# Pre-norm tiles interleaved with the lead projection unit, one lead routine shared by FFN and mixer, GpSimd elementwise work moved to Vector

A Trainium2 kernel in Tile, reviewed for correctness before it was run.

## The reference

~~~python
import jax, jax.numpy as jnp
from jax import lax
import numpy as np
D_MODEL = 1024
BATCH = 1
SEQ = 512
DEPTH = 2
HEAD_DIM = 64
ROPE_THETA = 10000.0
EPS = 1e-6
DIL_GROUPS = ((128, 1), (512, 4), (2048, 16))
DIL_HEADS_PER_GROUP = D_MODEL // 256
DIL_HEADS = len(DIL_GROUPS) * DIL_HEADS_PER_GROUP
DIL_WIDTH = DIL_HEADS * HEAD_DIM
DIL_OUT_WIDTH = DIL_HEADS_PER_GROUP * HEAD_DIM
CONV_CH = D_MODEL // 2
CONV_WIDTH = 31
DIFF_HEADS = D_MODEL // 256
DIFF_WIDTH = DIFF_HEADS * 2 * HEAD_DIM
ATTN_BLOCK = 128
D_FF = ((8 * D_MODEL // 3 + 127) // 128) * 128
N_BRANCH = 3
IN_SPLIT_SIZES = (DIL_WIDTH, DIL_WIDTH, DIL_WIDTH, DIFF_WIDTH, DIFF_WIDTH, DIFF_WIDTH,
                  2 * CONV_CH, N_BRANCH * D_MODEL)
IN_WIDTH = sum(IN_SPLIT_SIZES)
kernel_name = 'hybrid_gated_dilated_conv_diffattn_macaron'
def _rmsnorm(x, g):
    xf = x.astype(jnp.float32)
    y = xf * lax.rsqrt(jnp.mean(xf * xf, axis=-1, keepdims=True) + EPS)
    return (y * g.astype(jnp.float32)).astype(x.dtype)
def _layernorm(x, g, b):
    xf = x.astype(jnp.float32)
    mu = jnp.mean(xf, axis=-1, keepdims=True)
    var = jnp.mean(jnp.square(xf - mu), axis=-1, keepdims=True)
    y = (xf - mu) * lax.rsqrt(var + EPS)
    return (y * g.astype(jnp.float32) + b.astype(jnp.float32)).astype(x.dtype)
def _swiglu(h, wg, wu, wd):
    return (jax.nn.silu(h @ wg) * (h @ wu)) @ wd
def _rope_tables(seq, dim):
    inv = ROPE_THETA ** (-jnp.arange(0, dim, 2, dtype=jnp.float32) / dim)
    ang = jnp.arange(seq, dtype=jnp.float32)[:, None] * inv[None, :]
    return jnp.cos(ang), jnp.sin(ang)
def _apply_rope(x, cos, sin):
    x1, x2 = jnp.split(x.astype(jnp.float32), 2, axis=-1)
    c, s = cos[:, None, :], sin[:, None, :]
    return jnp.concatenate([x1 * c - x2 * s, x2 * c + x1 * s], axis=-1).astype(x.dtype)
def _banded_window_attention(q, k, v, back):
    n, length, h, hd = q.shape
    blk = back
    nb = -(-length // blk)
    pad = nb * blk - length
    padw = ((0, 0), (0, pad), (0, 0), (0, 0))
    q, k, v = (jnp.pad(t, padw) for t in (q, k, v))
    qb = q.reshape(n, nb, blk, h, hd)
    kb = k.reshape(n, nb, blk, h, hd)
    vb = v.reshape(n, nb, blk, h, hd)
    prev = lambda t: jnp.pad(t, ((0, 0), (1, 0), (0, 0), (0, 0), (0, 0)))[:, :nb]
    kc = jnp.concatenate([prev(kb), kb], axis=2)
    vc = jnp.concatenate([prev(vb), vb], axis=2)
    s = jnp.einsum('nbqhd,nbkhd->nbhqk', qb, kc,
                   preferred_element_type=jnp.float32) * (hd ** -0.5)
    qpos = jnp.arange(blk)[:, None] + blk
    kpos = jnp.arange(2 * blk)[None, :]
    rel = qpos - kpos
    band = (rel >= 0) & (rel <= back)
    has_prev = (jnp.arange(nb) > 0)[:, None, None] | (kpos >= blk)[None]
    mask = band[None] & has_prev
    s = jnp.where(mask[None, :, None], s, -jnp.inf)
    m = jnp.max(s, axis=-1, keepdims=True)
    p = jnp.exp(s - m)
    denom = jnp.sum(p, axis=-1)
    o = jnp.einsum('nbhqk,nbkhd->nbqhd', p, vc.astype(jnp.float32))
    o = o / jnp.moveaxis(denom, 2, 3)[..., None]
    lse = jnp.moveaxis(m[..., 0] + jnp.log(denom), 2, 3)
    o = o.reshape(n, nb * blk, h, hd)[:, :length]
    lse = lse.reshape(n, nb * blk, h)[:, :length]
    return o, lse
def _dilated_group(q, k, v, window, dilation):
    b, s, h, hd = q.shape
    sub_len = s // dilation
    def split_phase(t):
        return t.reshape(b, sub_len, dilation, h, hd).transpose(0, 2, 1, 3, 4).reshape(
            b * dilation, sub_len, h, hd)
    o, lse = _banded_window_attention(split_phase(q), split_phase(k), split_phase(v),
                                      window // dilation)
    o = o.reshape(b, dilation, sub_len, h, hd).transpose(0, 2, 1, 3, 4).reshape(b, s, h, hd)
    lse = lse.reshape(b, dilation, sub_len, h).transpose(0, 2, 1, 3).reshape(b, s, h)
    return o, lse
def _dilated_attention(q, k, v):
    b, s = q.shape[:2]
    outs, lses = [], []
    for g, (window, dilation) in enumerate(DIL_GROUPS):
        hs = slice(g * DIL_HEADS_PER_GROUP, (g + 1) * DIL_HEADS_PER_GROUP)
        o, lse = _dilated_group(q[:, :, hs], k[:, :, hs], v[:, :, hs], window, dilation)
        outs.append(o)
        lses.append(lse)
    wts = jax.nn.softmax(jnp.stack(lses, axis=0), axis=0)
    o = jnp.sum(wts[..., None] * jnp.stack(outs, axis=0), axis=0)
    return o.reshape(b, s, DIL_OUT_WIDTH)
def _conformer_conv(u, conv_w, conv_b, norm_g, norm_b):
    a, gt = jnp.split(u, 2, axis=-1)
    z = a * jax.nn.sigmoid(gt)
    zp = jnp.pad(z, ((0, 0), (CONV_WIDTH - 1, 0), (0, 0)))
    y = lax.conv_general_dilated(zp, conv_w[:, None, :], window_strides=(1,), padding='VALID',
                                 dimension_numbers=('NWC', 'WIO', 'NWC'),
                                 feature_group_count=CONV_CH) + conv_b
    return jax.nn.silu(_layernorm(y, norm_g, norm_b))
def _lambda_init(layer):
    return 0.8 - 0.6 * float(np.exp(-0.3 * layer))
def _diff_attention(q, k, v, lam, subln_g, lambda_init):
    b, s = q.shape[:2]
    scale = HEAD_DIM ** -0.5
    outs = []
    for i in range(s // ATTN_BLOCK):
        lo, hi = i * ATTN_BLOCK, (i + 1) * ATTN_BLOCK
        sc = jnp.einsum('bqhcd,bkhcd->bhcqk', q[:, lo:hi], k[:, :hi],
                        preferred_element_type=jnp.float32) * scale
        causal = (lo + jnp.arange(ATTN_BLOCK))[:, None] >= jnp.arange(hi)[None, :]
        p = jax.nn.softmax(jnp.where(causal, sc, -jnp.inf), axis=-1)
        a = p[:, :, 0] - lam * p[:, :, 1]
        outs.append(jnp.einsum('bhqk,bkhe->bqhe', a, v[:, :hi].astype(jnp.float32)))
    o = jnp.concatenate(outs, axis=1)
    o = _rmsnorm(o, subln_g) * (1.0 - lambda_init)
    return o.reshape(b, s, DIFF_WIDTH)
def setup_inputs(seed: int = 0) -> dict:
    key = jax.random.key(seed)
    ks = iter(jax.random.split(key, 32))
    nrm = lambda shape, scale: scale * jax.random.normal(next(ks), shape, jnp.float32)
    gain = lambda shape: 1.0 + nrm(shape, 0.02)
    L = DEPTH
    return {
        'x': nrm((BATCH, SEQ, D_MODEL), 1.0),
        'ffn1_norm_pre': gain((L, D_MODEL)),
        'ffn1_norm_post': gain((L, D_MODEL)),
        'ffn1_w_gate': nrm((L, D_MODEL, D_FF), D_MODEL ** -0.5),
        'ffn1_w_up': nrm((L, D_MODEL, D_FF), D_MODEL ** -0.5),
        'ffn1_w_down': nrm((L, D_FF, D_MODEL), D_FF ** -0.5),
        'mix_norm_pre': gain((L, D_MODEL)),
        'mix_norm_post': gain((L, D_MODEL)),
        'w_in': nrm((L, D_MODEL, IN_WIDTH), D_MODEL ** -0.5),
        'b_gate': nrm((L, N_BRANCH * D_MODEL), 0.1),
        'conv_w': nrm((L, CONV_WIDTH, CONV_CH), CONV_WIDTH ** -0.5),
        'conv_b': nrm((L, CONV_CH), 0.02),
        'conv_norm_g': gain((L, CONV_CH)),
        'conv_norm_b': nrm((L, CONV_CH), 0.02),
        'lambda_q1': nrm((L, HEAD_DIM), 0.1),
        'lambda_k1': nrm((L, HEAD_DIM), 0.1),
        'lambda_q2': nrm((L, HEAD_DIM), 0.1),
        'lambda_k2': nrm((L, HEAD_DIM), 0.1),
        'diff_subln': gain((L, 2 * HEAD_DIM)),
        'w_proj_a': nrm((L, DIL_OUT_WIDTH, D_MODEL), DIL_OUT_WIDTH ** -0.5),
        'w_proj_b': nrm((L, CONV_CH, D_MODEL), CONV_CH ** -0.5),
        'w_proj_c': nrm((L, DIFF_WIDTH, D_MODEL), DIFF_WIDTH ** -0.5),
        'w_out': nrm((L, D_MODEL, D_MODEL), D_MODEL ** -0.5),
        'ffn2_norm_pre': gain((L, D_MODEL)),
        'ffn2_norm_post': gain((L, D_MODEL)),
        'ffn2_w_gate': nrm((L, D_MODEL, D_FF), D_MODEL ** -0.5),
        'ffn2_w_up': nrm((L, D_MODEL, D_FF), D_MODEL ** -0.5),
        'ffn2_w_down': nrm((L, D_FF, D_MODEL), D_FF ** -0.5),
    }
def reference(x, ffn1_norm_pre, ffn1_norm_post, ffn1_w_gate, ffn1_w_up, ffn1_w_down,
              mix_norm_pre, mix_norm_post, w_in, b_gate, conv_w, conv_b, conv_norm_g, conv_norm_b,
              lambda_q1, lambda_k1, lambda_q2, lambda_k2, diff_subln,
              w_proj_a, w_proj_b, w_proj_c, w_out,
              ffn2_norm_pre, ffn2_norm_post, ffn2_w_gate, ffn2_w_up, ffn2_w_down):
    b, s, _ = x.shape
    cos, sin = _rope_tables(s, HEAD_DIM)
    offsets = [int(o) for o in np.cumsum(IN_SPLIT_SIZES)[:-1]]
    f32 = jnp.float32
    for l in range(DEPTH):
        h = _rmsnorm(x, ffn1_norm_pre[l])
        x = x + 0.5 * _rmsnorm(_swiglu(h, ffn1_w_gate[l], ffn1_w_up[l], ffn1_w_down[l]),
                               ffn1_norm_post[l])
        h = _rmsnorm(x, mix_norm_pre[l])
        proj = h @ w_in[l]
        qa, ka, va, qc, kc, vc, conv_in, gate_pre = jnp.split(proj, offsets, axis=-1)
        qa = _apply_rope(qa.reshape(b, s, DIL_HEADS, HEAD_DIM), cos, sin)
        ka = _apply_rope(ka.reshape(b, s, DIL_HEADS, HEAD_DIM), cos, sin)
        va = va.reshape(b, s, DIL_HEADS, HEAD_DIM)
        oa = _dilated_attention(qa, ka, va).astype(x.dtype)
        ob = _conformer_conv(conv_in, conv_w[l], conv_b[l], conv_norm_g[l], conv_norm_b[l])
        lam_init = _lambda_init(l)
        lam = (jnp.exp(jnp.sum(lambda_q1[l].astype(f32) * lambda_k1[l].astype(f32)))
               - jnp.exp(jnp.sum(lambda_q2[l].astype(f32) * lambda_k2[l].astype(f32)))
               + lam_init)
        qc = _apply_rope(qc.reshape(b, s, 2 * DIFF_HEADS, HEAD_DIM), cos, sin).reshape(
            b, s, DIFF_HEADS, 2, HEAD_DIM)
        kc = _apply_rope(kc.reshape(b, s, 2 * DIFF_HEADS, HEAD_DIM), cos, sin).reshape(
            b, s, DIFF_HEADS, 2, HEAD_DIM)
        vc = vc.reshape(b, s, DIFF_HEADS, 2 * HEAD_DIM)
        oc = _diff_attention(qc, kc, vc, lam, diff_subln[l], lam_init).astype(x.dtype)
        ya = oa @ w_proj_a[l]
        yb = ob @ w_proj_b[l]
        yc = oc @ w_proj_c[l]
        gates = jax.nn.sigmoid(gate_pre + b_gate[l]).reshape(b, s, N_BRANCH, D_MODEL)
        merged = gates[:, :, 0] * ya + gates[:, :, 1] * yb + gates[:, :, 2] * yc
        x = x + _rmsnorm(merged @ w_out[l], mix_norm_post[l])
        h = _rmsnorm(x, ffn2_norm_pre[l])
        x = x + 0.5 * _rmsnorm(_swiglu(h, ffn2_w_gate[l], ffn2_w_up[l], ffn2_w_down[l]),
                               ffn2_norm_post[l])
    return x
_drawn_inputs = setup_inputs
def setup_inputs(seed=0):
    import zlib
    import numpy as np
    out = dict(_drawn_inputs(seed))
    spreads = {}
    factors = {'ffn1_norm_post': 3.378,
     'mix_norm_post': 2.727,
     'conv_norm_g': 10.805,
     'conv_norm_b': 3.861,
     'diff_subln': 10.222,
     'ffn2_norm_pre': 4.348,
     'ffn2_norm_post': 17.835}
    for name, (base, spread) in spreads.items():
        noise = np.random.default_rng([zlib.crc32(name.encode()), seed]).standard_normal(out[name].shape)
        drawn = base * np.exp(spread * noise) if base else spread * noise
        out[name] = __import__('jax').numpy.asarray(drawn.astype(out[name].dtype))
    for name, factor in factors.items():
        out[name] = (out[name] * factor).astype(out[name].dtype)
    return out
~~~

## The kernel before

This version passed the check below.

Parts that the change does not touch are left out, as marked.

~~~python
from contextlib import ExitStack
from itertools import chain
import numpy as np
import concourse.bass as bass
import concourse.tile as tile
from concourse import mybir
from concourse._compat import with_exitstack
F32 = mybir.dt.float32
F32R = mybir.dt.float32r
BF16 = mybir.dt.bfloat16
AF = mybir.ActivationFunctionType
ALU = mybir.AluOpType
AX = mybir.AxisListType
PSUM = bass.MemoryType.PSUM
P = 128
T = 512
NT = 4
D = 1024
KD = 8
L = 2
FF = 2816
NF = 22
HD = 64
CW = 31
NCH = 4
EPS = 1e-6
BIG = 1e30
QC0, KC0, VC0, CV0, GT0 = 2304, 2816, 3328, 3840, 4864
QA0, KA0, VA0 = 0, 768, 1536
TAIL = 8
HLB = 4
FUSE = False
ZRB = 6
PRE_UP = 60
CST = [("ident", 128), ("cos", 512), ("sin", 512), ("mc", 512), ("m0", 256), ("m12", 256)]
CST_W = sum(w for _, w in CST)
PPL = CW * NCH + 24 + 3 * NCH + 1
# ... lines 38 to 40 left out
def kernel_body(ctx: ExitStack, tc: tile.TileContext, a, out):
    nc = tc.nc
    V, S, G, PE, SY = nc.vector, nc.scalar, nc.gpsimd, nc.tensor, nc.sync
    def bc(t):
        return t.bitcast(F32)
    per = ctx.enter_context(tc.tile_pool(name="per", bufs=1))
    wp = ctx.enter_context(tc.tile_pool(name="wp", bufs=2))
    sp = ctx.enter_context(tc.tile_pool(name="sp", bufs=2))
    psum = ctx.enter_context(tc.tile_pool(name="psum", bufs=1, space=PSUM))
    BANKS = {"pm": 3, "ps": 2, "pt": 2, "po": 1}
    def bank(tag, shape=(P, T)):
        return psum.tile(list(shape), F32, tag=tag, name=tag, bufs=BANKS[tag])
    dram = ctx.enter_context(tc.tile_pool(name="dram", bufs=1, space=bass.MemoryType.DRAM))
    xs = []
    xpool = []
    def x_in(src, between=None):
        cm = tc.tile_pool(name="xp", bufs=1, reuse_waits="tile")
        xp = cm.__enter__()
        xpool.append(cm)
        for t in range(NT):
            xt = xp.tile([P, D], F32, name=f"x{t}", tag=f"x{t}")
            SY.dma_start(xt, src[t * P:(t + 1) * P, :])
            xs.append(xt)
            if between is not None:
                between(t)
    def x_out(dst):
        for t in range(NT):
            for c in (slice(0, T), slice(T, D)):
                SY.dma_start(dst[t * P:(t + 1) * P, c], xs[t][:, c])
        xs.clear()
        xpool.pop().__exit__(None, None, None)
    junk = [per.tile([P, T], BF16, name=f"junk{i}", tag=f"junk{i}") for i in range(2)]
    ident = per.tile([P, P], F32, name="ident")
    eps = per.tile([P, 2], F32, name="eps")
    V.memset(eps[:, 0:1], EPS)
    nlam = per.tile([P, L], F32, name="nlam")
    lams = per.tile([P, L, 2], F32, name="lams")
    per.tile([P, 8], F32, name="pad")
    sp.tile([P, 16], F32, tag="pad", name="pad", bufs=1)
    ctx.enter_context(tc.tile_pool(name="edge", bufs=1, side="right")).tile([P, 56], F32, name="pad")
    def lambdas():
        lamv = wp.tile([P, L, 4, HD], F32, tag="raw", name="lamv", bufs=2)
        lam_src = a["lam"]
        SY.dma_start(lamv.rearrange("p l n d -> p (l n d)"),
                     bass.AP(tensor=lam_src.tensor, offset=lam_src.offset, ap=[[0, P], [1, L * 4 * HD]]))
        lamp = wp.tile([P, L, 2, HD], F32, tag="raw", name="lamp", bufs=2)
        V.tensor_mul(lamp, lamv[:, :, 0::2, :], lamv[:, :, 1::2, :])
# ... lines 88 to 94 left out
    def split(raw, into=None):
        if into is None:
            hi = wp.tile(list(raw.shape), F32R, tag="hi", name="hi", bufs=HLB)
            lo = wp.tile(list(raw.shape), F32R, tag="lo", name="lo", bufs=HLB)
        else:
            hi, lo = into
        S.activation(hi, raw, AF.Copy)
        last = V.tensor_sub(lo, raw, bc(hi))
        for _ in range(min(pace[0], len(tapq))):
            tapq.pop(0)(last)
        return hi, lo
    def load(src, k, n):
        raw = wp.tile([P, k, n], F32, tag="raw", name="raw", bufs=2)
        SY.dma_start(raw, src.rearrange("(k p) n -> p k n", p=P))
        return raw
    def col_chunks(src, c0, c1, step=256):
        for c in range(c0, c1, step):
            raw = load(src[:, c:c + step], KD, step)
            for s in range(0, step, P):
                yield c + s, split(raw[:, :, s:s + P])
    def mm3(ps, sh, sl, mh, ml, first, last, check=True):
        PE.matmul(ps, sl, mh, start=first, stop=False, skip_group_check=not check)
        PE.matmul(ps, sh, mh, start=False, stop=False, skip_group_check=not check)
        PE.matmul(ps, sh, ml, start=False, stop=last, skip_group_check=not check)
    def proj_group(chunks, hh, hl):
        ps = [bank("pm") for _ in chunks]
        for p_, (wh, wl) in zip(ps, chunks):
            for k in range(KD):
                mm3(p_, wh[:, k, :], wl[:, k, :], hh[:, k, :], hl[:, k, :], k == 0, k == KD - 1)
        return ps
    def lead_unit(wg, wu, hb, raws=None):
        if raws is None:
            raws = [load(w[:, 0:2 * P], KD, 2 * P) for w in (wg, wu)]
        wts = {(f, j): split(raws[j][:, :, f * P:(f + 1) * P]) for f in range(2) for j in range(2)}
        H = T // 2
        whole = [bank("pm") for _ in range(2)]
        parts = [bank("pt") for _ in range(2)]
        for s in range(2):
            c = slice(s * H, (s + 1) * H)
            outs = [(whole[0], c, s == 0), (whole[1], c, s == 0),
                    (parts[s], slice(0, H), True), (parts[s], slice(H, T), False)]
            for (f, j), (z, d, first) in zip(((0, 0), (0, 1), (1, 0), (1, 1)), outs):
                for k in range(KD):
                    wh, wl = (w[:, k, :] for w in wts[f, j])
                    m = hb[:, :, k, c]
                    PE.matmul(z[:, d], wl, m[:, 0, :], start=first and k == 0, stop=False, skip_group_check=True)
                    if FUSE:
                        o = z.rearrange("p (a n) -> p a n", n=H)[:, d.start // H:d.start // H + 1, :]
                        PE.matmul(o.to_broadcast([P, 2, H]), wh, m, start=False, stop=k == KD - 1,
                                  skip_group_check=True)
                    else:
                        PE.matmul(z[:, d], wh, m[:, 0, :], start=False, stop=False, skip_group_check=True)
                        PE.matmul(z[:, d], wh, m[:, 1, :], start=False, stop=k == KD - 1, skip_group_check=True)
        return [[(slice(0, T), *whole)],
                [(slice(s * H, (s + 1) * H), parts[s][:, 0:H], parts[s][:, H:T]) for s in range(2)]]
    def proj_lead(w, c0, c1, hh, hl, spare, raws=None):
        if raws is None:
            raws = [load(w[j][:, c:c + 256], KD, 256) for j, c in ((0, c0), (1, c1))]
        wts = {}
        for f in range(2):
            for j in range(2):
                raw = raws[j][:, :, f * P:(f + 1) * P]
                if (f, j) != (1, 1):
                    wh, wl = split(raw)
                    wts[f, j] = [(wh[:, k, :], wl[:, k, :]) for k in range(KD)]
                else:
                    wts[f, j] = []
                    for s in range(0, KD, 4):
                        pair_ = [z.rearrange("p (k n) -> p k n", n=P) for z in spare()]
                        wh, wl = split(raw[:, s:s + 4, :], pair_)
                        wts[f, j] += [(wh[:, k, :], wl[:, k, :]) for k in range(4)]
        H = T // 2
        whole = [bank("pm") for _ in range(2)]
        parts = []
        for s in range(2):
            c = slice(s * H, (s + 1) * H)
            two = bank(("pm", "po")[s])
            parts.append(two)
            outs = [whole[0][:, c], whole[1][:, c], two[:, 0:H], two[:, H:T]]
            for (f, j), o in zip(((0, 0), (0, 1), (1, 0), (1, 1)), outs):
                for k in range(KD):
                    wh, wl = wts[f, j][k]
                    mm3(o, wh, wl, hh[:, k, c], hl[:, k, c], k == 0, k == KD - 1, check=False)
        yield [(slice(0, T), whole[0], whole[1])]
        yield [(slice(s * H, (s + 1) * H), parts[s][:, 0:H], parts[s][:, H:T]) for s in range(2)]
    def bcast_row(row):
        g = sp.tile([P, D], F32, tag="gain", name="gain", bufs=2)
        SY.dma_start(g, bass.AP(tensor=row.tensor, offset=row.offset, ap=[[0, P], [1, D]]))
        return g
    def rstd(ms, tag, bias=None, scale=1.0):
        n = ms.shape[1]
        r = sp.tile([P, n], F32, tag="rstd" + tag, name="rstd", bufs=4 if n == 1 else 1)
        S.activation(r, ms, AF.Sqrt, bias=eps[:, 0:1] if bias is None else bias, scale=scale)
        V.reciprocal(r, r)
        return r
    def partial(ms, scale):
        V.tensor_scalar(ms, ms, scale, scale * EPS, op0=ALU.mult, op1=ALU.add)
    def sumsq(src, acc, which):
        S.activation(junk[which][:, 0:src.shape[1]], src, AF.Square, scale=1.0 / 32.0, accum_out=acc)
    def prenorm(row, g=None):
        first = g is not None
        if g is None:
            g = bcast_row(row)
        hb = per.tile([P, 2, KD, T], F32R, tag="hb", name="hb")
        hh, hl = hb[:, 0], hb[:, 1]
        with tc.high_priority(offset=PRE_UP):
            prenorm_tiles(g, hh, hl, first)
        return hb
    def prenorm_tiles(g, hh, hl, first):
        for t in range(NT):
            h = [sp.tile([P, T], F32, tag="h", name="h", bufs=4) for _ in range(2)]
            ms = [sp.tile([P, 1], F32, tag="mspre", name="ms", bufs=4) for _ in range(2)]
            for j in range(2):
                if not first:
                    G.tensor_mul(h[j], xs[t][:, j * T:(j + 1) * T], g[:, j * T:(j + 1) * T])
                sumsq(xs[t][:, j * T:(j + 1) * T], ms[j], 1)
            partial(ms[0], 1.0)
            r = rstd(ms[1], "pre", ms[0])
            for j in range(2):
                if first:
                    c = slice(j * T, (j + 1) * T)
                    V.scalar_tensor_tensor(h[j], xs[t][:, c], r, g[:, c], op0=ALU.mult, op1=ALU.mult)
                else:
                    V.tensor_scalar_mul(h[j], h[j], r)
                pt = bank(("pt", "ps")[j], (P, 4, P))
                for k in range(4):
                    PE.transpose(pt[:, k, :], h[j][:, k * P:(k + 1) * P], ident)
                dh = hh[:, 4 * j:4 * j + 4, t * P:(t + 1) * P]
                S.activation(dh, pt, AF.Copy)
                V.tensor_sub(hl[:, 4 * j:4 * j + 4, t * P:(t + 1) * P], pt, bc(dh))
    def proj_out(K, stat, ntail, slots, w, row, half_step):
        g = bcast_row(row)
        ss = [[sp.tile([P, 1], F32, tag="ss", name="ss", bufs=8) for _ in range(2)] for _ in range(NT)]
        yg = []
        for half in range(2):
            ps = [bank(b_) for b_ in (("pm", "pm", "pm", "ps") if half == 0 else ("pt", "ps", "pt", "po"))]
            c0 = half * T
            tail = K - (2 if half == 0 else ntail)
            parts, pairs = {}, {}
            for k0 in range(0, K, 4):
                kn = min(4, K - k0)
                raw = load(w[k0 * P:(k0 + kn) * P, c0:c0 + T], kn, T)
                for s in range(0, kn, 2):
                    k = k0 + s
                    for u in range(2):
                        pairs[k + u] = stat(k + u)
                    if slots is None or half == 0 or k < tail:
                        wh, wl = split(raw[:, s:s + 2, :])
                        for u in range(2):
                            parts[k + u] = (wh[:, u, :], wl[:, u, :])
                    else:
                        for u in range(2):
                            parts[k + u] = split(raw[:, s + u, :], slots[k + u - tail]())
                ops = [(k, t) for k in range(k0, min(k0 + kn, tail)) for t in range(NT)]
                if k0 + kn == K:
                    ops += [(k, t) for t in range(NT) for k in range(tail, K)]
                for k, t in ops:
                    sh, sl = pairs[k]
                    wh, wl = parts[k]
                    mm3(ps[t], sh[:, t * P:(t + 1) * P], sl[:, t * P:(t + 1) * P], wh, wl, k == 0, k == K - 1)
            for t in range(NT):
                sumsq(ps[t], ss[t][half], 0)
                if half == 0:
                    y = sp.tile([P, T], F32, tag="t2k", name="yg", bufs=5)
                    yg.append(y)
                else:
                    y = ps[t]
                V.tensor_mul(y, ps[t], g[:, c0:c0 + T])
                if half == 0:
                    partial(ss[t][0], 4.0 if half_step else 1.0)
                else:
                    r = rstd(ss[t][1], "post", ss[t][0], 4.0 if half_step else 1.0)
                    V.scalar_tensor_tensor(xs[t][:, 0:T], yg[t], r, xs[t][:, 0:T], op0=ALU.mult, op1=ALU.add)
                    V.scalar_tensor_tensor(xs[t][:, T:D], y, r, xs[t][:, T:D], op0=ALU.mult, op1=ALU.add)
    def product(dst, sw, mv, start):
        for f in range(2):
            for k in range(4):
                c = slice(f * P, (f + 1) * P)
                sh, sl = sw[0][:, k, c], sw[1][:, k, c]
                m = mv[:, :, k, :]
                PE.matmul(dst[:, f, :], sl, m[:, 0, :], start=start and f == 0 and k == 0, stop=False, skip_group_check=True)
                if FUSE:
                    PE.matmul(dst[:, f:f + 1, :].to_broadcast([P, 2, T // 2]), sh, m, start=False, stop=k == 3,
                              skip_group_check=True)
                else:
                    PE.matmul(dst[:, f, :], sh, m[:, 0, :], start=False, stop=False, skip_group_check=True)
                    PE.matmul(dst[:, f, :], sh, m[:, 1, :], start=False, stop=k == 3, skip_group_check=True)
    def ffn(pre, post, wg, wu, wd, early=None):
        gain, raws = early or (None, None)
        H = T // 2
        hb = prenorm(pre, gain)
        with tc.tile_pool(name="inner", bufs=1, reuse_waits="tile") as ip:
            inner = [ip.tile([P, 2, T], F32, tag=f"i{u}", name="inner") for u in range(NF // 2)]
            t2k = lambda name: sp.tile([P, 2, H], F32, tag="t2k", name=name, bufs=5)
            with tc.tile_pool(name="comb", bufs=1, reuse_waits="tile") as cp:
                def comb(name):
                    return cp.tile([P, 4, H], F32, tag="s", name=name, bufs=4)
                def block(k, t):
                    return hb[:, :, 4 * k:4 * k + 4, t * H:(t + 1) * H]
                if early:
                    own = [bank(tag) for tag in ("pm", "pm", "pm", "po")]
                    for z in own:
                        PE.matmul(z.rearrange("p (k n) -> p k n", n=P), hb[:, 0, 0, 0:P], hb[:, 0, 0:4, 0:P],
                                  start=True, stop=True, skip_group_check=True)
                    for z in own:
                        S.activation(junk[0][:, 0:1], z[:, 0:1], AF.Copy)
                lead = lead_unit(wg, wu, hb, raws)
                b = {}
                def added(k, t):
                    b[k, t] = inner[NF // 2 - 1 - 2 * k - t].rearrange("p a (b n) -> p (a b) n", n=H)
                    z = block(k, t)
                    V.tensor_add(b[k, t], bc(z[:, 0]), bc(z[:, 1]))
                tt = {}
                def tsplit(i, z):
                    tt[i] = cp.tile([P, 2, 4, H], F32R, tag=f"t{i}", name="t")
                    split(z, (tt[i][:, 0], tt[i][:, 1]))
                fl = lambda z: z.rearrange("p a b -> p (a b)")
                added(0, 0)
                added(0, 1)
                V.tensor_sub(fl(b[0, 0]), fl(b[0, 0]), fl(b[0, 1]))
                added(1, 1)
                V.tensor_sub(fl(b[0, 1]), fl(b[1, 1]), fl(b[0, 1]))
                V.scalar_tensor_tensor(fl(b[1, 1]), fl(b[1, 1]), -1.0, fl(b[0, 0]), op0=ALU.mult, op1=ALU.subtract)
                tsplit(6, b[1, 1])
                added(1, 0)
                for f, pieces in enumerate(lead):
                    for c, pg, pu in pieces:
                        z = inner[0][:, f, c]
                        S.activation(z, pg, AF.Silu)
                        V.tensor_mul(z, z, pu)
                def pbank(tag):
                    return bank(tag, (P, 2, H))
                late = []
                for u in range(1, NF // 2):
                    c0 = u * 2 * P
                    rg, ru = [load(w_[:, c0:c0 + 2 * P], KD, 2 * P) for w_ in (wg, wu)]
                    w11, w12, w21, w22 = rg[:, 0:4, :], rg[:, 4:8, :], ru[:, 0:4, :], ru[:, 4:8, :]
                    X, W = pbank("ps"), pbank("pm")
                    Vb, Y = pbank("pt"), pbank("pm" if u % 2 == 0 else "po")
                    it = inner[u]
                    s1, s2 = comb("s1"), comb("s2")
                    o11 = split(w11)
                    V.tensor_add(s1, w21, w22)
                    V.tensor_add(s2, s1, w11)
                    product(X, o11, block(0, 0), True)
                    S.activation(W, X, AF.Copy)
                    os2 = split(s2)
                    for f_ in late:
                        f_()
                    late.clear()
                    product(X, os2, tt[6], False)
                    S.activation(Vb, X, AF.Copy)
                    o12 = split(w12)
                    s4, s3 = comb("s4"), comb("s3")
                    V.tensor_add(s4, s2, w12)
                    V.tensor_add(s3, w11, w21)
                    product(W, o12, block(1, 0), False)
                    g1 = t2k("g1")
                    S.activation(g1, W, AF.Silu)
                    if u == 1:
                        tsplit(5, b[0, 0])
                        V.scalar_tensor_tensor(fl(b[1, 0]), fl(b[1, 1]), -1.0, fl(b[1, 0]), op0=ALU.mult, op1=ALU.subtract)
                        tsplit(4, b[1, 0])
                    os1 = split(s1)
                    product(X, os1, tt[5], False)
                    S.activation(Y, X, AF.Copy)
                    o22 = split(w22)
                    product(Vb, o22, tt[4], False)
                    a2 = t2k("a2")
                    V.tensor_copy(a2, Y)
                    V.tensor_sub(a2, Vb, a2)
                    if u == 1:
                        tsplit(7, b[0, 1])
                    os3 = split(s3)
                    product(X, os3, tt[7], False)
                    V.tensor_add(a2, a2, X)
                    V.scalar_tensor_tensor(it[:, :, 0:H], a2, -1.0, g1, op0=ALU.mult, op1=ALU.mult)
                    def finish(X=X, Y=Y, s4=s4, it=it, t2k=t2k):
                        product(Y, split(s4), block(1, 1), False)
                        g2 = t2k("g2")
                        S.activation(g2, Y, AF.Silu)
                        V.scalar_tensor_tensor(it[:, :, H:T], X, -1.0, g2, op0=ALU.mult, op1=ALU.mult)
                    late.append(finish)
                    if early and u == 2:
                        lambdas()
                late[0]()
            with tc.tile_pool(name="pairs", bufs=1, reuse_waits="tile") as pp:
                def stat(k):
                    if k < 2:
                        into = tuple(sp.tile([P, T], F32R, tag="h", name="i" + u, bufs=4) for u in "hl")
                    else:
                        into = tuple(pp.tile([P, T], F32R, tag="i" + u, name="i" + u, bufs=11) for u in "hl")
                    return split(inner[k // 2][:, k % 2, :], into)
                proj_out(NF, stat, TAIL - 2, None, wd, post, True)
    def mixer(l):
        hb = prenorm(a["mix_norm_pre"][l])
        hh, hl = hb[:, 0], hb[:, 1]
        xd = dram.tile([T, D], F32, tag=f"xd{l}", name="xd")
        x_out(xd)
        wi = a["w_in"][l]
        def proj_t(chunk):
            return proj_group([chunk], hh, hl)[0]
        mrg = tc.tile_pool(name="mrg", bufs=1, side="right", reuse_waits="tile")
        with tc.tile_pool(name="mix", bufs=1, reuse_waits="tile") as mp:
            ppl = mp.tile([P, 192], F32, name="ppl")
# ... lines 400 to 407 left out
            def ring(dt, name):
                return mp.tile([P, T], dt, tag="ring", name=name, bufs=20)
            def ztile(n, name):
                return mp.tile([P, n], F32, tag="zr", name=name, bufs=ZRB)
            def put(dst, ps, scale=None, view=lambda z: z):
                dh, dl = dst
                if scale is None:
                    S.activation(view(dh), ps, AF.Copy)
                    V.tensor_sub(view(dl), ps, bc(view(dh)))
                else:
                    S.activation(view(dh), ps, AF.Copy, scale=scale)
                    V.scalar_tensor_tensor(view(dl), ps, scale, bc(view(dh)), op0=ALU.mult, op1=ALU.subtract)
            cvp = tc.tile_pool(name="cv", bufs=1, reuse_waits="tile")
            cp = cvp.__enter__()
            with tc.tile_pool(name="att", bufs=1, reuse_waits="tile") as ap:
                ys = []
                taps = []
                def conv(c0):
                    cg0, ca0 = CV0 + 512 + c0 * P, CV0 + c0 * P
                    if c0 == 0:
                        zc = proj_lead((wi, wi), cg0, ca0, hh, hl, lambda: (ring(F32R, "wh"), ring(F32R, "wl")))
                    else:
                        zc = ([(slice(0, T), *proj_group([gc[1], uc[1]], hh, hl))]
                              for gc, uc in zip(col_chunks(wi, cg0, cg0 + 2 * P), col_chunks(wi, ca0, ca0 + 2 * P)))
                    for pieces in zc:
                        sg = sp.tile([P, T], F32, tag="t2k", name="sg", bufs=5)
                        z = cp.tile([P, CW - 1 + T], F32, tag="z", name="z", bufs=4)
                        V.memset(z[:, 0:CW - 1], 0.0)
                        zt = z[:, CW - 1:]
                        for c, pt, pz in pieces:
                            S.activation(sg[:, c], pt, AF.Sigmoid)
                            V.tensor_mul(zt[:, c], pz, sg[:, c])
                        taps.append(z)
                def tap(y, z, c, j, after):
                    with tc.issue_after(after.ins):
                        if j == 0:
                            V.tensor_scalar(y, z[:, 0:T], cw[:, c, 0:1], cb[:, c:c + 1], op0=ALU.mult, op1=ALU.add)
                        else:
                            V.scalar_tensor_tensor(y, z[:, j:j + T], cw[:, c, j:j + 1], y, op0=ALU.mult, op1=ALU.add)
                def conv_taps(rate):
                    pace[0] = rate
                    while taps:
                        z, c = taps.pop(0), len(ys)
                        y = cp.tile([P, T], F32, tag="y", name="y", bufs=4)
                        ys.append(y)
                        tapq.extend(lambda after, y=y, z=z, c=c, j=j: tap(y, z, c, j, after) for j in range(CW))
                conv(0)
                conv_taps(1)
                cs = ap.tile([P, CST_W - P], F32, tag="cs", name="cs")
# ... lines 457 to 461 left out
                def rotate(ps, scale, d, phased):
                    raw = ztile(T, "raw")
                    sw = ztile(T, "sw")
                    S.activation(raw, ps, AF.Copy, scale=scale)
                    if phased:
                        dv = d.rearrange("p (r i) -> p i r", r=4)
# ... lines 468 to 476 left out
                    V.tensor_add(dv, dv, vw(sw))
                def rope(c0, n, scale, phased):
                    dst = []
                    ch = col_chunks(wi, c0, c0 + n * P)
# ... lines 481 to 486 left out
                def turned(g):
                    res = []
                    for c0, scale in ((QC0, -0.125), (KC0, 1.0)):
                        for _, w_ in col_chunks(wi, c0 + g * 256, c0 + g * 256 + 2 * P):
                            d = sp.tile([P, T], F32, tag="h", name="d", bufs=4)
# ... lines 492 to 494 left out
                def heads(ds):
                    res = [[], []]
                    for i, d in enumerate(ds):
# ... lines 498 to 500 left out
                        if i < 2:
                            lo = mp.tile([P, T], F32R, tag="zr", name="lo", bufs=ZRB)
# ... lines 503 to 513 left out
                LOE = V
                d01 = turned(0)
                def proj_n(c0, n, stat, tag):
                    res = [ap.tile([P, n], F32, tag=tag, name="v", bufs=4) for _ in range(NT)]
# ... lines 518 to 542 left out
                def stile(n, name):
                    tag, bufs = ("t2k", 5) if name == "s" else ("h", 4)
                    return sp.tile([P, n], F32, tag=tag, name=name, bufs=bufs)
# ... lines 546 to 558 left out
                oc = [ap.tile([P, NT, P], F32, tag="on", name="ocn", bufs=4) for _ in range(4)]
                ocs = ap.tile([P, 32], F32, tag="ocs", name="ocs")[:, 0:NT * 4]
                for h in range(4):
                    for i in range(NT):
                        n = (i + 1) * P
                        st = sp.tile([P, 6], F32, tag="cst", name="cst", bufs=4)
# ... lines 565 to 583 left out
                        jk = sp.tile([P, P], F32, tag="jk", name="jk", bufs=2)
# ... lines 585 to 591 left out
                subs = sp.tile([P, 1], F32, tag="subs", name="subs")
# ... lines 593 to 603 left out
                o0 = [ap.tile([P, 4, 66], F32, tag="on", name="o0", bufs=4) for _ in range(NT)]
                o0r = ap.tile([P, 4, 4, 66], F32, tag="o0r", name="o0r")
# ... lines 606 to 622 left out
                o1 = [ap.tile([P, 4, HD], F32, tag="on", name="o1", bufs=4) for _ in range(4)]
                st1 = mp.tile([P, 2, 4, 4], F32, tag="st1", name="st1")
# ... lines 625 to 639 left out
                w = ap.tile([P, 6, 4, 4], F32, tag="wts", name="wts")
# ... lines 641 to 656 left out
                for f in range(2):
                    pt = bank("pt", (P, 4, P))
                    for r4 in range(4):
                        PE.transpose(pt[:, r4, :], o1[r4][:, 2 * f:2 * f + 2, :].rearrange("p h d -> p (h d)"), ident)
                    put(oa_hl[f], pt, view=lambda z: z.rearrange("p (i r) -> p r i", r=4))
                late = mp.tile([P, 2, 4, 4], F32, tag="st1", name="late").rearrange("p a b c -> p (a b c)")
                V.tensor_copy(late[:, 0:24], bg)
            gp = mrg.__enter__()
            mm, ms = [], []
            def mpair(d):
                return tuple(gp.tile([P, T], F32R, tag=f"m{u}{d}", name="m" + u) for u in "hl")
            gch = [col_chunks(wi, GT0 + b * D, GT0 + (b + 1) * D) for b in range(3)]
            def gate(b, d, first):
                ps = proj_t(next(gch[b])[1])
                gt = ztile(T, "gt")
                bias = late[:, b * 8 + d:b * 8 + d + 1]
                if first:
                    S.activation(gt, ps, AF.Copy)
                    S.activation(gt, gt, AF.Sigmoid, bias=bias)
                else:
                    S.activation(gt, ps, AF.Sigmoid, bias=bias)
                return gt
            def branch(gt, wh, wl, k0, hls):
                ps = bank("pm")
                for k, (mh, ml) in enumerate(hls):
                    mm3(ps, wh[:, k0 + k, :], wl[:, k0 + k, :], mh, ml, k == 0, k == len(hls) - 1)
                return V.tensor_mul(gt, gt, ps)
            for dp in range(0, KD, 2):
                gts = [[gate(b, dp + j, dp == 0) for j in range(2)] for b in (2, 0)]
                wca = wp.tile([P, KD, 256], F32, tag="raw", name="wca", bufs=2)
                cols = slice(dp * P, (dp + 2) * P)
                SY.dma_start(wca[:, 0:4, :], a["w_proj_c"][l][:, cols].rearrange("(k p) n -> p k n", p=P))
                SY.dma_start(wca[:, 4:6, :], a["w_proj_a"][l][:, cols].rearrange("(k p) n -> p k n", p=P))
                for j in range(2):
                    wh, wl = split(wca[:, 0:6, j * P:(j + 1) * P])
                    branch(gts[0][j], wh, wl, 0, oc_hl)
                    flush = branch(gts[1][j], wh, wl, 4, oa_hl)
                    m_ = ring(F32, "m")
                    G.tensor_add(m_, gts[0][j], gts[1][j])
                    ms.append(m_)
            while tapq:
                tapq.pop(0)(flush)
            pace[0] = 0
            yn = []
            for t in range(NT):
                pn = bank("pt")
                for c in range(NCH):
                    PE.transpose(pn[:, c * P:(c + 1) * P], ys[c][:, t * P:(t + 1) * P], ident)
                bs = sp.tile([P, 6], F32, tag="bs", name="bs")
                mv = sp.tile([P, 2], F32, tag="mv", name="mv", bufs=4)
# ... lines 707 to 709 left out
                n_ = sp.tile([P, T], F32, tag="t2k", name="yn", bufs=5)
                V.tensor_scalar(n_, pn, mv[:, 0:1], r, op0=ALU.subtract, op1=ALU.mult)
                yn.append(n_)
            for c in range(NCH):
                pt = bank("pt")
                for t in range(NT):
                    PE.transpose(pt[:, t * P:(t + 1) * P], yn[t][:, c * P:(c + 1) * P], ident)
                S.activation(ys[c], pt, AF.Silu, bias=cbn[:, c:c + 1], scale=cg[:, c:c + 1])
            ob_hl = [[ring(F32R, "ob") for s in "hl"] for h in range(4)]
            for c in range(NCH):
                put(ob_hl[c], ys[c])
            for dp in range(0, KD, 2):
                gts = [gate(1, dp + j, False) for j in range(2)]
                wb = wp.tile([P, KD, 256], F32, tag="raw", name="wb", bufs=2)
                cols = slice(dp * P, (dp + 2) * P)
                SY.dma_start(wb[:, 0:4, :], a["w_proj_b"][l][:, cols].rearrange("(k p) n -> p k n", p=P))
                for j in range(2):
                    wh, wl = split(wb[:, 0:4, j * P:(j + 1) * P])
                    branch(gts[j], wh, wl, 0, ob_hl)
                    G.tensor_add(gts[j], gts[j], ms[dp + j])
                    mm.append(mpair(dp + j))
                    S.activation(mm[dp + j][0], gts[j], AF.Copy)
                    V.tensor_sub(mm[dp + j][1], gts[j], bc(mm[dp + j][0]))
            cvp.__exit__(None, None, None)
        x_in(xd)
        with tc.tile_pool(name="tw", bufs=1, reuse_waits="tile") as tw:
            tails = [lambda d=d: tuple(tw.tile([P, T], F32R, tag=f"t{u}{d}", name="t" + u) for u in "hl") for d in range(TAIL)]
            proj_out(KD, lambda k: mm[k], TAIL, tails, a["w_out"][l], a["mix_norm_post"][l], False)
        mrg.__exit__(None, None, None)
    gain0 = []
    raws0 = [wp.tile([P, KD, 256], F32, tag="raw", name="raw", bufs=2) for _ in range(2)]
# ... lines 741 to 743 left out
    def between(t):
        if t == 0:
            gain0.append(bcast_row(a["ffn1_norm_pre"][0]))
            SY.dma_start(ident, a["cst"][:, 0:P])
        elif t == 2:
            piece(0, 0)
# ... lines 750 to 755 left out
    for l in range(L):
        ffn(a["ffn1_norm_pre"][l], a["ffn1_norm_post"][l], a["ffn1_w_gate"][l], a["ffn1_w_up"][l], a["ffn1_w_down"][l],
            (gain0[0], raws0) if l == 0 else None)
        mixer(l)
        ffn(a["ffn2_norm_pre"][l], a["ffn2_norm_post"][l], a["ffn2_w_gate"][l], a["ffn2_w_up"][l], a["ffn2_w_down"][l])
    x_out(out[0])
def _constants():
    f = np.float32
    inv = (10000.0 ** (-np.arange(0, HD, 2) / float(HD))).astype(f)
    ang = np.arange(T, dtype=f)[:, None] * inv[None, :]
    c, s = np.cos(ang).T, np.sin(ang).T
    cos = np.concatenate([c] * 4, axis=0)
# ... lines 768 to 789 left out
_DIRECT = ["x", "ffn1_norm_pre", "ffn1_norm_post", "ffn1_w_gate", "ffn1_w_up", "ffn1_w_down",
           "mix_norm_pre", "mix_norm_post", "w_in", "w_proj_a", "w_proj_b", "w_proj_c", "w_out",
           "ffn2_norm_pre", "ffn2_norm_post", "ffn2_w_gate", "ffn2_w_up", "ffn2_w_down"]
def kernel(**inputs):
# ... lines 794 to 803 left out
    for n, v in host.items():
        arrays[f"in_{n}_dram"] = v
        aps[n] = nc.dram_tensor(f"in_{n}_dram", v.shape, mybir.dt.from_np(v.dtype), kind="ExternalInput").ap()
    out = nc.dram_tensor("out_0_dram", (1, T, D), F32, kind="ExternalOutput").ap()
# ... lines 808 to 812 left out
~~~

## The change

The FFN's lead unit needs only the first half of the sequence for its first pass, so only pre-norm tiles 0 and 1 are made up front. Tiles 2 and 3 are slotted between the lead unit's matmul groups, with `tc.issue_after` pinning their transposes behind a chosen matmul. The mixer's first convolution projection now uses the same `lead_unit` in place of `proj_lead`. The GpSimd multiply in the pre-norm becomes one fused Vector instruction, the GpSimd adds in the merge move to Vector, and the unused `FUSE` path is removed.

~~~diff
--- before.py
+++ after.py
@@ -28,9 +28,8 @@
 QC0, KC0, VC0, CV0, GT0 = 2304, 2816, 3328, 3840, 4864
 QA0, KA0, VA0 = 0, 768, 1536
 TAIL = 8
 HLB = 4
-FUSE = False
 ZRB = 6
 PRE_UP = 60
 CST = [("ident", 128), ("cos", 512), ("sin", 512), ("mc", 512), ("m0", 256), ("m12", 256)]
 CST_W = sum(w for _, w in CST)
@@ -121,63 +120,30 @@
         for p_, (wh, wl) in zip(ps, chunks):
             for k in range(KD):
                 mm3(p_, wh[:, k, :], wl[:, k, :], hh[:, k, :], hl[:, k, :], k == 0, k == KD - 1)
         return ps
-    def lead_unit(wg, wu, hb, raws=None):
+    def lead_unit(w, c0, c1, hb, tiles, raws=None):
         if raws is None:
-            raws = [load(w[:, 0:2 * P], KD, 2 * P) for w in (wg, wu)]
+            raws = [load(w[j][:, c:c + 2 * P], KD, 2 * P) for j, c in ((0, c0), (1, c1))]
         wts = {(f, j): split(raws[j][:, :, f * P:(f + 1) * P]) for f in range(2) for j in range(2)}
         H = T // 2
         whole = [bank("pm") for _ in range(2)]
         parts = [bank("pt") for _ in range(2)]
         for s in range(2):
             c = slice(s * H, (s + 1) * H)
             outs = [(whole[0], c, s == 0), (whole[1], c, s == 0),
                     (parts[s], slice(0, H), True), (parts[s], slice(H, T), False)]
-            for (f, j), (z, d, first) in zip(((0, 0), (0, 1), (1, 0), (1, 1)), outs):
+            for g, ((f, j), (z, d, first)) in enumerate(zip(((0, 0), (0, 1), (1, 0), (1, 1)), outs)):
                 for k in range(KD):
-                    wh, wl = (w[:, k, :] for w in wts[f, j])
+                    wh, wl = (w_[:, k, :] for w_ in wts[f, j])
                     m = hb[:, :, k, c]
                     PE.matmul(z[:, d], wl, m[:, 0, :], start=first and k == 0, stop=False, skip_group_check=True)
-                    if FUSE:
-                        o = z.rearrange("p (a n) -> p a n", n=H)[:, d.start // H:d.start // H + 1, :]
-                        PE.matmul(o.to_broadcast([P, 2, H]), wh, m, start=False, stop=k == KD - 1,
-                                  skip_group_check=True)
-                    else:
-                        PE.matmul(z[:, d], wh, m[:, 0, :], start=False, stop=False, skip_group_check=True)
-                        PE.matmul(z[:, d], wh, m[:, 1, :], start=False, stop=k == KD - 1, skip_group_check=True)
+                    PE.matmul(z[:, d], wh, m[:, 0, :], start=False, stop=False, skip_group_check=True)
+                    end = PE.matmul(z[:, d], wh, m[:, 1, :], start=False, stop=k == KD - 1, skip_group_check=True)
+                if s == 0 and g in (1, 2):
+                    tiles((g + 1,), end)
         return [[(slice(0, T), *whole)],
                 [(slice(s * H, (s + 1) * H), parts[s][:, 0:H], parts[s][:, H:T]) for s in range(2)]]
-    def proj_lead(w, c0, c1, hh, hl, spare, raws=None):
-        if raws is None:
-            raws = [load(w[j][:, c:c + 256], KD, 256) for j, c in ((0, c0), (1, c1))]
-        wts = {}
-        for f in range(2):
-            for j in range(2):
-                raw = raws[j][:, :, f * P:(f + 1) * P]
-                if (f, j) != (1, 1):
-                    wh, wl = split(raw)
-                    wts[f, j] = [(wh[:, k, :], wl[:, k, :]) for k in range(KD)]
-                else:
-                    wts[f, j] = []
-                    for s in range(0, KD, 4):
-                        pair_ = [z.rearrange("p (k n) -> p k n", n=P) for z in spare()]
-                        wh, wl = split(raw[:, s:s + 4, :], pair_)
-                        wts[f, j] += [(wh[:, k, :], wl[:, k, :]) for k in range(4)]
-        H = T // 2
-        whole = [bank("pm") for _ in range(2)]
-        parts = []
-        for s in range(2):
-            c = slice(s * H, (s + 1) * H)
-            two = bank(("pm", "po")[s])
-            parts.append(two)
-            outs = [whole[0][:, c], whole[1][:, c], two[:, 0:H], two[:, H:T]]
-            for (f, j), o in zip(((0, 0), (0, 1), (1, 0), (1, 1)), outs):
-                for k in range(KD):
-                    wh, wl = wts[f, j][k]
-                    mm3(o, wh, wl, hh[:, k, c], hl[:, k, c], k == 0, k == KD - 1, check=False)
-        yield [(slice(0, T), whole[0], whole[1])]
-        yield [(slice(s * H, (s + 1) * H), parts[s][:, 0:H], parts[s][:, H:T]) for s in range(2)]
     def bcast_row(row):
         g = sp.tile([P, D], F32, tag="gain", name="gain", bufs=2)
         SY.dma_start(g, bass.AP(tensor=row.tensor, offset=row.offset, ap=[[0, P], [1, D]]))
         return g
@@ -190,39 +156,40 @@
     def partial(ms, scale):
         V.tensor_scalar(ms, ms, scale, scale * EPS, op0=ALU.mult, op1=ALU.add)
     def sumsq(src, acc, which):
         S.activation(junk[which][:, 0:src.shape[1]], src, AF.Square, scale=1.0 / 32.0, accum_out=acc)
+    normed = [None]
     def prenorm(row, g=None):
         first = g is not None
         if g is None:
             g = bcast_row(row)
         hb = per.tile([P, 2, KD, T], F32R, tag="hb", name="hb")
         hh, hl = hb[:, 0], hb[:, 1]
-        with tc.high_priority(offset=PRE_UP):
-            prenorm_tiles(g, hh, hl, first)
-        return hb
-    def prenorm_tiles(g, hh, hl, first):
-        for t in range(NT):
+        def tiles(ts, after=None):
+            with tc.high_priority(offset=PRE_UP):
+                prenorm_tiles(g, hh, hl, first, ts, after)
+        tiles((0, 1))
+        return hb, tiles
+    def prenorm_tiles(g, hh, hl, first, ts, after):
+        for t in ts:
             h = [sp.tile([P, T], F32, tag="h", name="h", bufs=4) for _ in range(2)]
             ms = [sp.tile([P, 1], F32, tag="mspre", name="ms", bufs=4) for _ in range(2)]
             for j in range(2):
-                if not first:
-                    G.tensor_mul(h[j], xs[t][:, j * T:(j + 1) * T], g[:, j * T:(j + 1) * T])
                 sumsq(xs[t][:, j * T:(j + 1) * T], ms[j], 1)
             partial(ms[0], 1.0)
             r = rstd(ms[1], "pre", ms[0])
             for j in range(2):
-                if first:
-                    c = slice(j * T, (j + 1) * T)
-                    V.scalar_tensor_tensor(h[j], xs[t][:, c], r, g[:, c], op0=ALU.mult, op1=ALU.mult)
-                else:
-                    V.tensor_scalar_mul(h[j], h[j], r)
+                c = slice(j * T, (j + 1) * T)
+                V.scalar_tensor_tensor(h[j], xs[t][:, c], r, g[:, c], op0=ALU.mult, op1=ALU.mult)
                 pt = bank(("pt", "ps")[j], (P, 4, P))
-                for k in range(4):
-                    PE.transpose(pt[:, k, :], h[j][:, k * P:(k + 1) * P], ident)
+                with ExitStack() as order:
+                    if after is not None:
+                        order.enter_context(tc.issue_after(after.ins))
+                    for k in range(4):
+                        PE.transpose(pt[:, k, :], h[j][:, k * P:(k + 1) * P], ident)
                 dh = hh[:, 4 * j:4 * j + 4, t * P:(t + 1) * P]
                 S.activation(dh, pt, AF.Copy)
-                V.tensor_sub(hl[:, 4 * j:4 * j + 4, t * P:(t + 1) * P], pt, bc(dh))
+                normed[0] = V.tensor_sub(hl[:, 4 * j:4 * j + 4, t * P:(t + 1) * P], pt, bc(dh))
     def proj_out(K, stat, ntail, slots, w, row, half_step):
         g = bcast_row(row)
         ss = [[sp.tile([P, 1], F32, tag="ss", name="ss", bufs=8) for _ in range(2)] for _ in range(NT)]
         yg = []
@@ -272,18 +239,14 @@
                 c = slice(f * P, (f + 1) * P)
                 sh, sl = sw[0][:, k, c], sw[1][:, k, c]
                 m = mv[:, :, k, :]
                 PE.matmul(dst[:, f, :], sl, m[:, 0, :], start=start and f == 0 and k == 0, stop=False, skip_group_check=True)
-                if FUSE:
-                    PE.matmul(dst[:, f:f + 1, :].to_broadcast([P, 2, T // 2]), sh, m, start=False, stop=k == 3,
-                              skip_group_check=True)
-                else:
-                    PE.matmul(dst[:, f, :], sh, m[:, 0, :], start=False, stop=False, skip_group_check=True)
-                    PE.matmul(dst[:, f, :], sh, m[:, 1, :], start=False, stop=k == 3, skip_group_check=True)
+                PE.matmul(dst[:, f, :], sh, m[:, 0, :], start=False, stop=False, skip_group_check=True)
+                PE.matmul(dst[:, f, :], sh, m[:, 1, :], start=False, stop=k == 3, skip_group_check=True)
     def ffn(pre, post, wg, wu, wd, early=None):
         gain, raws = early or (None, None)
         H = T // 2
-        hb = prenorm(pre, gain)
+        hb, tiles = prenorm(pre, gain)
         with tc.tile_pool(name="inner", bufs=1, reuse_waits="tile") as ip:
             inner = [ip.tile([P, 2, T], F32, tag=f"i{u}", name="inner") for u in range(NF // 2)]
             t2k = lambda name: sp.tile([P, 2, H], F32, tag="t2k", name=name, bufs=5)
             with tc.tile_pool(name="comb", bufs=1, reuse_waits="tile") as cp:
@@ -297,9 +260,9 @@
                         PE.matmul(z.rearrange("p (k n) -> p k n", n=P), hb[:, 0, 0, 0:P], hb[:, 0, 0:4, 0:P],
                                   start=True, stop=True, skip_group_check=True)
                     for z in own:
                         S.activation(junk[0][:, 0:1], z[:, 0:1], AF.Copy)
-                lead = lead_unit(wg, wu, hb, raws)
+                lead = lead_unit((wg, wu), 0, 0, hb, tiles, raws)
                 b = {}
                 def added(k, t):
                     b[k, t] = inner[NF // 2 - 1 - 2 * k - t].rearrange("p a (b n) -> p (a b) n", n=H)
                     z = block(k, t)
@@ -308,9 +271,10 @@
                 def tsplit(i, z):
                     tt[i] = cp.tile([P, 2, 4, H], F32R, tag=f"t{i}", name="t")
                     split(z, (tt[i][:, 0], tt[i][:, 1]))
                 fl = lambda z: z.rearrange("p a b -> p (a b)")
-                added(0, 0)
+                with tc.issue_after(normed[0].ins):
+                    added(0, 0)
                 added(0, 1)
                 V.tensor_sub(fl(b[0, 0]), fl(b[0, 0]), fl(b[0, 1]))
                 added(1, 1)
                 V.tensor_sub(fl(b[0, 1]), fl(b[1, 1]), fl(b[0, 1]))
@@ -386,9 +350,10 @@
                         into = tuple(pp.tile([P, T], F32R, tag="i" + u, name="i" + u, bufs=11) for u in "hl")
                     return split(inner[k // 2][:, k % 2, :], into)
                 proj_out(NF, stat, TAIL - 2, None, wd, post, True)
     def mixer(l):
-        hb = prenorm(a["mix_norm_pre"][l])
+        hb, tiles = prenorm(a["mix_norm_pre"][l])
+        tiles((2, 3))
         hh, hl = hb[:, 0], hb[:, 1]
         xd = dram.tile([T, D], F32, tag=f"xd{l}", name="xd")
         x_out(xd)
         wi = a["w_in"][l]
@@ -424,9 +389,9 @@
                 taps = []
                 def conv(c0):
                     cg0, ca0 = CV0 + 512 + c0 * P, CV0 + c0 * P
                     if c0 == 0:
-                        zc = proj_lead((wi, wi), cg0, ca0, hh, hl, lambda: (ring(F32R, "wh"), ring(F32R, "wl")))
+                        zc = lead_unit((wi, wi), cg0, ca0, hb, lambda ts, end: None)
                     else:
                         zc = ([(slice(0, T), *proj_group([gc[1], uc[1]], hh, hl))]
                               for gc, uc in zip(col_chunks(wi, cg0, cg0 + 2 * P), col_chunks(wi, ca0, ca0 + 2 * P)))
                     for pieces in zc:
@@ -691,9 +656,9 @@
                     wh, wl = split(wca[:, 0:6, j * P:(j + 1) * P])
                     branch(gts[0][j], wh, wl, 0, oc_hl)
                     flush = branch(gts[1][j], wh, wl, 4, oa_hl)
                     m_ = ring(F32, "m")
-                    G.tensor_add(m_, gts[0][j], gts[1][j])
+                    V.tensor_add(m_, gts[0][j], gts[1][j])
                     ms.append(m_)
             while tapq:
                 tapq.pop(0)(flush)
             pace[0] = 0
@@ -725,9 +690,9 @@
                 SY.dma_start(wb[:, 0:4, :], a["w_proj_b"][l][:, cols].rearrange("(k p) n -> p k n", p=P))
                 for j in range(2):
                     wh, wl = split(wb[:, 0:4, j * P:(j + 1) * P])
                     branch(gts[j], wh, wl, 0, ob_hl)
-                    G.tensor_add(gts[j], gts[j], ms[dp + j])
+                    V.tensor_add(gts[j], gts[j], ms[dp + j])
                     mm.append(mpair(dp + j))
                     S.activation(mm[dp + j][0], gts[j], AF.Copy)
                     V.tensor_sub(mm[dp + j][1], gts[j], bc(mm[dp + j][0]))
             cvp.__exit__(None, None, None)
~~~

## The check

The check is the build for the chip, then a run in the instruction-level simulator with its race detector on. The run must end, and the outputs must be finite and agree with the reference within bounds. The ways it can end:

A. it passes
B. a data race: two accesses to the same memory (SBUF, PSUM or DRAM) that nothing orders, a PSUM bank conflict among them
C. a semaphore race: a wait that different increments can meet, or an increment or clear that is not ordered with a wait and can change what the wait sees
D. deadlock or hang: instructions wait on each other for ever, whether the build finds the cycle, the simulator stops, or the run times out
E. NaN or inf turns up in an output or on the way
F. wrong values: finite, but they differ from the reference by more than the check allows
G. a read of memory that was never written or still holds another tile's data, or an access out of bounds
H. the build refuses the kernel: no space, an operand or instruction that the hardware rules do not allow, or a check of the builder such as low-precision accumulation
I. the chip stops the program with an error

## The review, before the run

**`hb` written in parts while it is being read.** `tiles((0, 1))` fills columns 0:256. Pass `s == 0` of `lead_unit` reads `c = slice(0, 256)` only. `tiles((g + 1,), end)` fires at g = 1 and g = 2, so tile 2 (columns 256:384) and tile 3 (384:512) are traced before any `s == 1` read of 256:512. The FFN's warm-up matmul reads `hb[:, 0, 0:4, 0:P]`, which is tile 0. The first read of columns 256:512 outside the lead, `added(0, 1)`, comes after `lead_unit` returns. The mixer calls `tiles((2, 3))` before `x_out(xd)` clears `xs`. No unwritten column is read. If the tracker sees the strided regions as overlapping, it only adds edges that follow code order.

**PSUM tag `pt`, two slots.** This is the place that deserves the least trust, because `parts` takes its two `pt` tiles by call before tiles 2 and 3 ask for theirs. Slots go by first write, so the order is t0, t1, t2, `parts[0]`, t3, `parts[1]`.
- t0 takes A, t1 takes B, and t2 takes A after t0 is evacuated.
- `parts[0]` takes B and keeps it until the lead's SiLU and multiply.
- t3 takes A after t2 is evacuated, and `parts[1]` takes A after t3.

`parts[1]` is first written in `s == 1`, whose moving operand needs t3's output anyway. At most two are live, and no holder waits for a later tile of the tag. The transposes of t2 wait for the end of group 1 and those of t3 for the end of group 2. Neither group depends on the tile that waits on it, so there is no cycle.

**Other slots.**
- `ps` has two, used only by the j = 1 transposes here.
- `pm` holds `whole` twice. The three early `own` banks are released by their `S.activation` reads.
- `hi` and `lo` have HLB = 4, and the lead takes exactly four pairs. No other split comes between them and their last matmul.
- `raw` has two, released by the splits.
- `h` and `mspre` have four each, two per tile. `gain` has two.
- In the mixer, `parts` now holds both `pt` banks instead of `pm` and `po`. The conv sigmoid and multiply release them before later `pt` users in code order. Four fewer `ring` tiles are used.

**Written bits.** The Trainium skill's page "PSUM — Partial Sum Buffer" says a starting matmul clears the bits of the whole bank in the quadrants it writes. `whole[i]` starts only at `s == 0`, so columns 256:512 are clear and `s == 1` overwrites them. `parts[s]` starts in group 2 and group 3 overwrites the other half. t3's transposes fall between those groups but go to another bank. The FFN already used this flag pattern and the mixer now inherits it.

**Mixer semantics.** j = 0 is the gate at `cg0` and j = 1 the value at `ca0`. `conv` takes `pt, pz` in that order from both returned pieces, as it did from `proj_lead`. The product order (low·high, high·high, high·low) equals `mm3`.

**`issue_after` edges.** `end` is a PE instruction and the block holds PE transposes. `normed[0]` is a Vector instruction from tile 3 and `added(0, 0)` is a Vector add. These edges only order issue. Real data and slot dependencies are tracked separately, and the linked pairs share no bytes.

**Vector replacements.** `scalar_tensor_tensor(h, x, r, g)` computes x·r·g; the old form was (x·g)·r, so only rounding differs. All operands start at partition 0. The two `V.tensor_add` calls use the same tiles as before and get tracked dependencies.

**Names and shapes.** `w` is now a tuple and the inner generator uses `w_`, so nothing is shadowed. `raws0` keeps shape [P, 8, 256]. `normed` is defined before use and holds tile 3's instruction when `ffn` reads it. `PE.matmul` must return an object with `.ins`, as the Vector calls do; this is the one builder assumption not visible in existing code.

Chances: A 85, B 2, C 1, D 5, E 1, F 2, G 1, H 3, I 0.

Forecast: A

## The result

The version passed the check. It also gave the right result on a Trainium2 chip.

## Why

The version passed the check and was right on a Trainium2 chip. No run with a part left out is shown. What follows is therefore read from the code, and each slip named is not run.

**`hb` is now filled in two steps.** `tiles((0, 1))` writes columns 0:256. In pass `s == 0` each product reads `m = hb[:, :, k, c]` with c = 0:256. `if s == 0 and g in (1, 2): tiles((g + 1,), end)` traces tile 2 after the second group and tile 3 after the third. The first read of columns 256:512 is in pass `s == 1`, so in code order the writes come first and the tracked dependency does the rest. Had the call stood under `s == 1`, that pass's first two groups would have been traced before tile 2, with nothing written in their half of the new `hb`. The mixer passes a do-nothing lambda, and is safe because `tiles((2, 3))` comes directly after its `prenorm`, before `x_out(xd)` clears `xs`.

**The two `pt` banks.** `parts = [bank("pt") for _ in range(2)]` is called before tiles 2 and 3 ask for theirs, but the slot goes by first write. In the FFN the first writes in code order are tile 0, tile 1, tile 2, `parts[0]` (third group of pass 0), tile 3, `parts[1]` (third group of pass 1).
- When tile 3 needs a slot, only `parts[0]` is still held. Tile 2's bank was last read by the `V.tensor_sub` into `hl`, which stands earlier in the code.
- `parts[1]` then follows tile 3, which is likewise evacuated earlier in the code.

So each waiter stands after the last read that frees its slot. Had `parts[1]` been first written in pass 0, ahead of tile 3, both slots would have been held. Tile 3 would then have waited for SiLU and multiply reads that stand after it. Had the reads of both banks depended on pass 1, which waits for tile 3, that would have been a cycle.

**Ordering edges.** `tc.issue_after(after.ins)` ties tile 2's transposes to the end of the second group and tile 3's to the end of the third. Those groups read only columns 0:256. `added(0, 0)` is tied to `normed[0]`, which by then holds tile 3's last Vector subtract. Every edge runs from earlier code to later code on one engine. The `pt` slot waits above run forward too, so the edges close no cycle with them.

**Accumulation bits.** The mixer takes over the FFN's flag pattern. The Trainium skill's page "PSUM — Partial Sum Buffer" says a starting matmul clears the bits of the whole bank in the quadrants it writes, and leaves the data. `whole` starts only at `s == 0`, so the other half finds clear bits and overwrites. `parts[s]` starts in the third group and the fourth overwrites the other half. In the FFN, tile 3's transposes fall between these two groups of pass 0 but go to another bank. Without the start on the third group, `parts[1]` could have added onto what the transposes left in its bank.

**Other changes.** The three products per k match `mm3`: low by high, high by high, high by low. The fused `scalar_tensor_tensor` changes only the order of two multiplications. The adds moved from GpSimd to Vector keep the same operands and tracked dependencies. In the mixer the fourth weight pair now uses the fourth `hi`/`lo` slot, which HLB = 4 covers.

**Not settled.** The runs show only that the whole is right. They do not show which orderings were ever close, nor whether the schedule kept the interleaving that the pins ask for. Some mixer lines are left out, so any use of `pt` in them is not seen.

## On a chip

A simulator pass leaves open whether the silicon's written-bits act as modelled, per quadrant and column and carried over from earlier kernels; this rests on the Trainium skill's page "PSUM — Partial Sum Buffer". Here the chip run shown gave the right result, which is one observation and not a proof over every timing.

## The review in hindsight

The forecast was right. The deciding step was the `pt` count: "Slots go by first write, so the order is t0, t1, t2, `parts[0]`, t3, `parts[1]`". Counting by `bank("pt")` calls would have put `parts[0]` and `parts[1]` ahead of tiles 2 and 3 and suggested a wait for reads that stand later, which the code does not have.

The second useful step was to pair each read of `hb` with its column half and set it against the trace order of `tiles((g + 1,), end)`. That closed the unwritten read for the FFN and, through `tiles((2, 3))`, for the mixer.

The one assumption it left open, that `PE.matmul` returns an object with `.ins`, is settled by the build having passed. No real flaw shows in the steps that carried the forecast.

## What to carry to other kernels

When a producer is split and slotted between its consumer's steps, list for each step which slice it reads and check that the write of that slice is traced earlier. Then list the first writes of every shared PSUM tag in code order, not the allocation calls, and check that each new tile's slot is freed by a read that stands before it. Where halves of one bank are accumulated separately and one half has no start of its own, find the start that clears the bank, check that it comes before the first product of that half, and make sure no other start hits that bank while a sum is open.
